# A change to a kernel

A Trainium2 kernel in Tile. Each change is traced through the code before it is run; then its result is given, and at the end why.

## The reference

~~~python
import numpy as np
def setup_inputs():
    batch, n_heads, seq_t, seq_s, channels = 8, 12, 512, 512, 64
    return {
        "x": np.random.randn(batch, n_heads, seq_t, channels).astype(np.float32),
        "y": np.random.randn(batch, n_heads, seq_s, channels).astype(np.float32),
    }
def reference(x: np.ndarray, y: np.ndarray) -> np.ndarray:
    return np.einsum('bhtc,bhsc->bhts', x, y).astype(np.float32)
import numpy as _np_drawn
_drawn = setup_inputs
def setup_inputs():
    _np_drawn.random.seed(105514959)
    return _drawn()
~~~

## The kernel

This version passes the check below.

~~~python
from contextlib import ExitStack
import concourse.bass as bass
import concourse.tile as tile
from concourse import bass_utils, mybir
from concourse._compat import with_exitstack
@with_exitstack
def kernel_body(
    ctx: ExitStack,
    tc: tile.TileContext,
    x: bass.AP,
    y: bass.AP,
    out: bass.AP,
):
    nc = tc.nc
    B, H, T, C = x.shape
    _, _, S, _ = y.shape
    P = 128
    G = 16
    Q = P // G
    R = T // Q
    NG = B * H // G
    NH = 2 * NG
    V = G // 4
    K = 8
    E = R // K
    D = 32
    SLOTS = 5
    TURNS = NH // 2
    fp32 = mybir.dt.float32
    bf16 = mybir.dt.bfloat16
    u32 = mybir.dt.uint32
    COPY = mybir.ActivationFunctionType.Copy
    assert C == 2 * D and S == T and R == 2 * D and Q * V == D
    xv = x.rearrange("b h t c -> (b h t c)").rearrange("(g p n) -> g p n", p=P, n=R * C)
    yv = y.rearrange("b h t c -> (b h t c)").rearrange("(g p n) -> g p n", p=P, n=R * C)
    ov = out.rearrange("b h t s -> (b h t s)").rearrange(
        "(o u h q n) -> o h q u n", u=2, h=V, q=Q * E, n=K * S
    )
    sb = ctx.enter_context(tc.tile_pool(name="sb", bufs=1))
    ps = ctx.enter_context(tc.tile_pool(name="ps", bufs=1, space=bass.MemoryType.PSUM))
    slots = [sb.tile([P, K * S], fp32, name=f"slot{i}") for i in range(SLOTS)]
    xks = [sb.tile([P, R, C], bf16, name=f"xk{i}") for i in range(NG - 1)]
    ybs = [[sb.tile([P, R // 2 * D], u32, name=f"yb{h}{i}") for i in range(NG - 1 + h)] for h in range(2)]
    xbs = [sb.tile([P, K * E * D], u32, name=f"xb{half}") for half in range(2)]
    xTs = [sb.tile([P, K * D * E], u32, name=f"xT{i}") for i in range(2)]
    yTs = [sb.tile([P, D * R // 2], u32, name=f"yT{i}") for i in range(2)]
    pms = [ps.tile([P, 4, S], fp32, name=f"pm{i}") for i in range(2)]
    engines = {"act": nc.scalar, "dve": nc.vector, "pool": nc.gpsimd, "pe": nc.tensor, "sp": nc.sync}
    sems, ticks, known, snaps, writer, readers = {}, {}, {e: {} for e in engines}, {}, {}, {}
    def need(name, points, known_by=None):
        best = {}
        for p, v in points:
            if known[name].get(p, 0) < v:
                best[p] = max(best.get(p, 0), v)
        for p, v in list(best.items()):
            if any(snaps[q, w].get(p, 0) >= v for q, w in best.items() if q != p):
                del best[p]
        if known_by is not None:
            assert all(p in dict(known_by) and v <= dict(known_by)[p] for p, v in best.items())
        for p, v in best.items():
            if known_by is None:
                engines[name].wait_ge(sems[p], v)
            known[name][p] = v
            for q, w in snaps[p, v].items():
                known[name][q] = max(known[name].get(q, 0), w)
    lanes = {"act": ("act", "ev"), "dve": ("dve", "tr")}
    def emit(name, make, reads=(), writes=(), dma=None, lane=None, known_by=None):
        points = [writer[r] for r in (*reads, *writes) if r in writer]
        points += [v for w in writes for v in readers.get(w, ())]
        if name == "pool" and name in ticks:
            points.append((name, ticks[name]))
        need(name, points, known_by)
        p, step = (lane or name, 1) if dma is None else (f"dma{dma}", 16)
        if p not in sems:
            sems[p] = tc.alloc_semaphore(p)
        if make is not None:
            make().then_inc(sems[p], step)
        at = (p, ticks.get(p, 0) + step)
        ticks[p] = at[1]
        snaps[at] = {**known[name], p: at[1]}
        if dma is None:
            for q in lanes.get(name, (name,)):
                snaps[at][q] = ticks.get(q, 0)
        for r in reads:
            readers.setdefault(r, []).append(at)
        for w in writes:
            writer[w], readers[w] = at, []
    made_slots, loaded = [], {}
    in_front = ["dve", "pool", "dve", "act"]
    def copy(name, dst, src, reads, writes):
        emit(
            name,
            lambda: nc.scalar.activation(dst, src, COPY)
            if name == "act"
            else engines[name].tensor_copy(dst, src),
            reads,
            writes,
        )
    def both(i):
        return [("slot", i, 0), ("slot", i, 1)]
    def slot():
        made_slots.append(len(made_slots) % SLOTS)
        return made_slots[-1]
    def load(n):
        i = loaded[n] = slot()
        emit(
            "sp",
            lambda: nc.sync.dma_start(slots[i], (yv if n % 2 else xv)[n // 2]),
            writes=both(i),
            dma=i,
        )
    def compress(n):
        i = loaded.pop(n)
        g = n // 2
        if n % 2 == 0:
            xk = g % (NG - 1)
            dst = xks[xk].rearrange("p r c -> p (r c)")
            copy("act", dst, slots[i], both(i), [("xk", xk)])
            return
        ys = slots[i].rearrange("p (r c) -> p r c", c=C)
        for half in range(2):
            b = g % (NG - 1 + half)
            yv2 = ybs[half][b].bitcast(bf16).rearrange("p (j c w) -> p j w c", j=R // 2, w=2)
            for ch in range(2):
                copy(
                    in_front[2 * half + ch],
                    yv2[ch * 64:(ch + 1) * 64],
                    ys[half * 64:(half + 1) * 64, :, ch * D:(ch + 1) * D].rearrange(
                        "p (j w) c -> p j w c", w=2
                    ),
                    both(i),
                    [("yb", half, b, ch)],
                )
    def mix(i, name, part):
        g, half = divmod(i, 2)
        ch, u = divmod(part, 2)
        lo = half * 64 + u * D
        xk = g % (NG - 1)
        xv2 = xbs[half].bitcast(bf16).rearrange("p (k e c u) -> p k e c u", k=K, e=E, u=2)
        copy(
            name,
            xv2[part * D:(part + 1) * D, :, :, :, u],
            xks[xk][lo:lo + D, :, ch * D:(ch + 1) * D].rearrange("p (e k) c -> p k e c", k=K),
            [("xk", xk)],
            [("xb", half, part)],
        )
    def transposes(i):
        g, half = divmod(i, 2)
        b = g % (NG - 1 + half)
        emit(
            "dve",
            lambda: nc.vector.transpose(
                xTs[half].rearrange("p (k r e) -> p k e r", k=K, e=E),
                xbs[half].rearrange("p (k e c) -> p k e c", k=K, e=E),
            ),
            [("xb", half, part) for part in range(4)],
            [("xT", half)],
        )
        emit(
            "dve",
            lambda: nc.vector.transpose(
                yTs[half].rearrange("p (r j) -> p j r", r=D),
                ybs[half][b].rearrange("p (j c) -> p j c", c=D),
            ),
            [("yb", half, b, ch) for ch in range(2)],
            [("yT", half)],
            lane="tr",
        )
    def products(o, k):
        evicted = 2 * o + k // 4 + 1
        emit("pe", None, [("xT", o // V % 2), ("yT", o // V % 2)], [("pm", k // 4)],
             known_by=[("ev", evicted), ("tr", o // V + 1)])
    def all_products():
        with nc.tensor.Fori(0, TURNS, 1) as t:
            for j in range(2 * V):
                half, h = divmod(j, V)
                xT = xTs[half].bitcast(bf16).rearrange("p (k h m) -> p k h m", k=K, h=V)
                yT = yTs[half].bitcast(bf16)
                if h == 0:
                    nc.tensor.wait_ge(sems["tr"], t * 2 + half + 1)
                for pm in range(2):
                    nc.tensor.wait_ge(sems["ev"], t * (4 * V) + 2 * j + pm + 1)
                    for b in range(4):
                        last = nc.tensor.matmul(
                            pms[pm][:, b, :], xT[:, 4 * pm + b, h, :], yT[:, h * S:(h + 1) * S],
                            start=True, stop=True,
                        )
                    last.then_inc(sems["pe"], 1)
    def store(o, s):
        i, h = divmod(o, V)
        emit(
            "sp",
            lambda: nc.sync.dma_start(ov[i, h], slots[s]),
            reads=both(s),
            dma=s,
        )
    def result(o, s):
        for k in range(0, K, 4):
            pm = k // 4
            products(o, k)
            emit(
                "act",
                lambda: nc.scalar.activation(
                    slots[s][:, k * S:(k + 4) * S], pms[pm].rearrange("p j s -> p (j s)"), COPY
                ),
                [("pm", pm)],
                [("slot", s, pm)],
                lane="ev",
            )
        store(o, s)
    def prepare(i):
        if i < NH:
            transposes(i)
        if i + 1 < NH:
            for part in range(4):
                mix(i + 1, "dve", part)
    with tc.tile_critical():
        sems["ev"] = tc.alloc_semaphore("ev")
        ticks["ev"] = 2
        nc.scalar.sem_inc(sems["ev"], 2)
        for g in range(SLOTS):
            load(g)
        for half, name in enumerate(("dve", "pool")):
            emit(
                name,
                lambda: engines[name].memset(xbs[half], 0.0),
                writes=[("xb", half, part) for part in range(4)],
            )
        front = []
        for n in range(2 * NG):
            if n == 11:
                result(3, slot())
            compress(n)
            mix(n // 4, "pool", n % 4)
            if n == 4:
                transposes(0)
            if n < 5:
                load(n + SLOTS)
            elif n in (6, 8):
                load(n // 2 + 7)
            elif n < 10:
                front.append(slot())
            if n > 7 and n < 11:
                result(n - 8, front[n - 8])
            if n == 9:
                transposes(1)
        prepare(2)
        for o in range(V, V * NH):
            result(o, slot())
            if o % V == V - 1:
                prepare(o // V + 2)
        all_products()
        for i, name in enumerate(("dve", "pool", "dve", "pool", "act")):
            need(name, [(f"dma{i}", ticks[f"dma{i}"])])
_INS = ['x', 'y']
_OUTS = [((8, 12, 512, 512), 'float32')]
def kernel(**inputs):
    import numpy as _np
    import concourse.bacc as _bacc
    import concourse.tile as _tile
    from concourse import mybir as _mybir
    from concourse.bass_utils import run_bass_kernel_spmd as _run
    nc = _bacc.Bacc("TRN2", target_bir_lowering=False, num_devices=1)
    arrays, args = {}, []
    for name in _INS:
        a = _np.ascontiguousarray(inputs[name])
        if a.dtype.kind in "iu":
            a = a.astype(_np.int64)
        arrays[f"in_{name}_dram"] = a
        args.append(nc.dram_tensor(f"in_{name}_dram", a.shape, _mybir.dt.from_np(a.dtype), kind="ExternalInput").ap())
    for i, (shape, dtype) in enumerate(_OUTS):
        dt = _mybir.dt.from_np(_np.dtype(dtype))
        args.append(nc.dram_tensor(f"out_{i}_dram", shape, dt, kind="ExternalOutput").ap())
    with _tile.TileContext(nc) as tc:
        kernel_body(tc, *args)
    r = _run(nc, [arrays], core_ids=[0])
    got = tuple(r.results[0][f"out_{i}_dram"] for i in range(len(_OUTS)))
    return got[0]
~~~

## The check

Each version is built for the chip and then run in the instruction-level simulator with its race detector on. The run must end, and the outputs must be finite and agree with the reference within bounds. A version can fail by a data race, a semaphore race, a deadlock, NaN or inf, wrong values, a read of memory that it has not written, or a refusal by the build. The simulator fills memory that was never written with NaN and refuses most reads of bytes that still belong to an earlier tile. Tile gives a tile its slot at its first write; tiles of one tag take their slots in the order in which the code first writes them, while other ready work may be reordered; a deadlock over slots is found when the kernel is built.

## Change 1, to the kernel above

~~~diff
--- before.py
+++ after.py
@@ -26,6 +26,7 @@
     D = 32
     SLOTS = 5
     TURNS = NH // 2
+    W = 2 * S
     fp32 = mybir.dt.float32
     bf16 = mybir.dt.bfloat16
     u32 = mybir.dt.uint32
@@ -186,11 +187,75 @@
                             start=True, stop=True,
                         )
                     last.then_inc(sems["pe"], 1)
+    def size(o):
+        return K * S - W if o == V * NH - 1 else K * S
+    def corner():
+        half, h = (NH - 1) % 2, V - 1
+        xT = xTs[half].bitcast(bf16).rearrange("p (k h m) -> p k h m", k=K, h=V)
+        yT = yTs[half].bitcast(bf16)
+        kept = [xks[1 + t].bitcast(fp32).rearrange("p r c -> p (r c)") for t in range(2)]
+        places = [(0, P, 96), (16, D, D)]
+        for t, name in enumerate(("act", "dve")):
+            lo, most, rows = places[t]
+            def make():
+                for j in range(2):
+                    for k in range(2):
+                        first = lo + j * D
+                        m = min(most, P - first)
+                        last = nc.tensor.matmul(
+                            pms[t][:m, 2 * j + k, :],
+                            xT[:, K - 2 + k, h, first:first + m],
+                            yT[:, h * S:(h + 1) * S],
+                            start=True, stop=True,
+                        )
+                return last
+            emit("pe", make, [("xT", half), ("yT", half)], [("pm", t)])
+            copy(
+                name, kept[t][:rows], pms[t].rearrange("p j s -> p (j s)")[:rows],
+                [("pm", t)], [("xk", 1 + t)],
+            )
+        dst = ov[NH - 1, h][:, :, K * S - W:].rearrange("(j e a) u n -> a u e j n", e=8, a=2)
+        dst4 = dst.rearrange("a u e j (c n) -> a u e c j n", c=4)
+        for i in range(4):
+            q, u = divmod(i, 2)
+            for eng, name, lo, hi, j in (("sp", "corner", 0, 4, 0), ("pool", "side", 5, 8, 0), ("pool", "side", 0, 8, 2)):
+                if hi - lo == 3:
+                    emit(
+                        "pool",
+                        lambda: nc.gpsimd.dma_start(
+                            xks[4][0:20:4, i, :D], xks[3][0:20:4, i, :D],
+                        ),
+                        reads=[("xk", 3)],
+                        writes=[("spare", i) if i else ("xk", 4)],
+                        dma="side",
+                    )
+                base = D * j + i
+                emit(
+                    eng,
+                    lambda: engines[eng].dma_start(
+                        dst[q, u, lo:hi, j:j + 2],
+                        kept[0][base + 4 * lo:base + 4 * hi:4].rearrange("p (j n) -> p j n", j=2)
+                        if base + 4 * hi <= P else
+                        kept[0][base + 4 * lo:base + 4 * hi - 3:4].rearrange("p (j n) -> p j n", j=2),
+                    ),
+                    reads=[("xk", 1)],
+                    dma=name,
+                )
+            for j in range(2):
+                emit(
+                    "sp",
+                    lambda: nc.sync.dma_start(
+                        dst4[q, u, 4, :, j],
+                        kept[1][i:i + 1, j * W:(j + 1) * W].rearrange("p (c n) -> p c n", c=4),
+                    ),
+                    reads=[("xk", 2)],
+                    dma="corner",
+                )
     def store(o, s):
         i, h = divmod(o, V)
         emit(
             "sp",
-            lambda: nc.sync.dma_start(ov[i, h], slots[s]),
+            lambda: nc.sync.dma_start(ov[i, h][:, :, :size(o)], slots[s][:, :size(o)]),
             reads=both(s),
             dma=s,
         )
@@ -201,7 +266,9 @@
             emit(
                 "act",
                 lambda: nc.scalar.activation(
-                    slots[s][:, k * S:(k + 4) * S], pms[pm].rearrange("p j s -> p (j s)"), COPY
+                    slots[s][:, k * S:min((k + 4) * S, size(o))],
+                    pms[pm].rearrange("p j s -> p (j s)")[:, :min(4 * S, size(o) - k * S)],
+                    COPY,
                 ),
                 [("pm", pm)],
                 [("slot", s, pm)],
@@ -250,6 +317,8 @@
             if o % V == V - 1:
                 prepare(o // V + 2)
         all_products()
+        corner()
+        need("pool", [(d, ticks[d]) for d in ("dmaside", "dmacorner")])
         for i, name in enumerate(("dve", "pool", "dve", "pool", "act")):
             need(name, [(f"dma{i}", ticks[f"dma{i}"])])
 _INS = ['x', 'y']
~~~

### Trace

1. The diff, in order.
 - `W = 2 * S` = 1024 is added.
 - `size(o)` gives 4096 − 1024 = 3072 for o = V*NH−1 = 47, else 4096.
 - `corner()` adds eight matmuls into `pms[0]`/`pms[1]`, an act copy and a dve copy into `xks[1]`, `xks[2]` viewed as fp32, DMAs on "sp" (semaphore `dmacorner`) and "pool" (`dmaside`), and DMAs from `xks[3]` to `xks[4]`.
 - `store` and `result` shorten the last result.
 - The tail calls `corner()` after `all_products()` and adds a pool `need` on both new semaphores.

2. Constants. B·H = 96, G = 16, NG = 6, NH = 12, V = 4, Q = 8, R = 64, K = 8, E = 8, TURNS = 6. `xks` has five tiles [128, 64, 64] bf16, 8192 bytes a row. As fp32 a row holds 2048 elements = 4·S. `pms[t]` is 4 banks, 2048 fp32, so `kept[t][:rows]` and the PSUM view match. SBUF gains nothing.

3. Shortened last result. For k = 4, the slot slice is 2048:min(4096, 3072) = 1024 elements, and the PSUM slice is min(2048, 3072−2048) = 1024. The store writes columns 0:3072 of `ov[11, 3]`. The omitted columns are k = 6, 7 of every row. Slot and PSUM agree.

4. Does `corner` compute the omitted values? `ov` is "o h q u n" with q = Q·E = 64, u = 2. An output partition of `slots` is therefore 2q + u in DMA order, while PSUM row m comes from `xT` column m. For o = 47: half = 11 % 2 = 1, h = 3. Main product pm = 1, b = 2, 3 reads `xT[:, 6, h]` and `xT[:, 7, h]`; `corner` reads `xT[:, K-2+k, h, first:first+m]`. The indices agree. Output row r, columns 3072:4096 holds k = 6 then 7.

5. Rows in `corner`. For t = 0: lo 0, most 128, rows 96. j = 0: first 0, m = 128, rows 0–127 in banks 0, 1. j = 1: first 32, m = min(128, 96) = 96, rows 32–127 at PSUM partitions 0–95 in banks 2, 3. The copy takes 96 rows, all written. So kept[0][p], columns j·1024.., holds output row p + 32j. For t = 1: lo 16, most 32. j = 0: rows 16–47; j = 1: first 48, rows 48–79. Copy 32 rows: kept[1][p] = row 16 + 32j + p.

6. Destination. `dst = ov[11,3][:, :, 3072:]` is q=64, u=2, n, rearranged "(j e a) u n -> a u e j n", e = 8, a = 2, so j = 4. Row = 2·(16j + 2e + a) + u = 32j + 4e + 2a + u. With i = 2q + u, the row is 32j + 4e + i.

7. The three bulk pieces per i.
 - sp, lo 0, hi 4, j 0: writes e = 0..3, j = 0, 1. Source base = i, partitions i : i+16 : 4, that is i, i+4, i+8, i+12; columns j. Row = p + 32j = 32j + 4e + i. Correct.
 - pool, 5..8, j 0: partitions i+20, i+24, i+28 (slice i+20:i+32:4). Correct.
 - pool, 0..8, j = 2: base = 64 + i; partitions 64+i … 64+i+28, that is up to 95 for i = 3. Row = 64 + i + 4e + 32j' = 32(2+j') + 4e + i. Correct. base + 32 ≤ 99, so ≤ 128 always; the else branch is never taken. Slice end 96 + i reaches past 96 though `kept[0]` has 128 partitions, so no overrun.
 Left over: e = 4, j = 0, 1: row 16 + 32j + i.

8. The small pieces: `dst4[q, u, 4, :, j]` with dst4 "a u e c j n" gives [c=4, n=256] at e = 4, j. Source `kept[1][i:i+1, j*W:(j+1)*W]` as [1, 4, 256]. kept[1][i] columns j = row 16 + 32j + i. Values are right. Shapes: destination [4, 256] against source [1, 4, 256], 1024 elements each. Does the DMA builder accept differing ranks? Similar bulk case: dst[q,u,lo:hi,j:j+2] is [4,2,1024], source [4,2,1024]; equal. In the passing code `store` writes [64, 2, 4096] from [128, 4096], a differing rank and dims that match in elements only. So rank mismatch is accepted there by element order; [1,4,256] against [4,256] is milder.

9. Lambdas capture loop variables late; does that bite? `emit` calls `make()` at once, so the values are current. `make` in `corner` likewise.

10. PE ordering. `all_products()` issues PE loop instructions; `corner` is traced after it, so its PE instructions follow. `emit("pe", make, …)` needs: writer of xT 1, yT 1 (dve lane "dve"/"tr" points), readers of ("pm", t) at the "ev" lane. `known["pe"]` was advanced by the `known_by` products to ev = 2·47 + t + 1 at most: after product 47, k = 4, ev 96 is known. Readers of pm 0 after result 47: ev tick 2 + 95 = 97; pm 1: 98. So PE waits ev ≥ 97, then ev ≥ 98. Writer of ("pm", t) is pe itself, known["pe"]["pe"] is not updated by emit, so PE waits on its own pe tick: 95, then 96; but if the ev snapshot covers pe ≥ 95 the point is dropped. Act's snapshot has known pe 95. All satisfiable.

11. xT for the last half: written by transposes(11), with tr 12 in the yT. PE knows tr 12 through `known_by` (47//4 + 1). xT's writer point ("dve", v) was covered by the tr snapshot. Fine. Does the last loop turn, t = 5, wait ev up to 5·16 + 14 + 1 + 1 = 96? Yes, and `tr` 12. The pe semaphore ends at 96; corner's two groups give 97, 98 with one increment on the last matmul. The skill page on TensorE states that matmuls complete in program order, so one increment suffices.

12. Act copy. `copy("act", kept[0][:96], …)` waits pe 97, and writes ("xk", 1): its readers are mix on dve or pool, and the previous writer act. The last mix from xk 1: g = 1 and g = 6 never occurs, so xk 1 belongs to group 1 alone; xk 0 to groups 0 and 5. Readers waits are formed by `emit`. dve copy: pe 98, readers of xk 2. dve transposes finish earlier. fp32 PSUM to fp32 SBUF, 96 and 32 partitions from 0: legal.

13. The pool semaphore. `mix(n // 4, "pool", ...)` is early. `emit("pool", …, dma="side")` first checks `name in ticks`, so pool waits for its own last compute tick. DMA points: ticks dmaside rise by 16 each. Is an unordered increment a problem? Two DMAs share a semaphore, but the only wait is at the full total.

14. Does anything wait on dmaside in the middle? The spare transfer writes ("xk", 4) for i = 0, else ("spare", i). `reads=[("xk", 3)]`. For i = 0: partitions 0:20:4, column row i, :32. For i = 1..3: key ("spare", i) is new, so no wait on readers of xk 4; but pool waited at i = 0, and later pool instructions come behind that wait. The bytes differ by index i, so writes are disjoint. Bytes of xk 3 were written by act, group 3, waited through writer at i = 0. Nobody reads xk 4 afterwards.

15. Does a DMA write to `xks[4]` meet readers? Readers of xk 4 are mixes for i = 8, 9 on dve; waited at i = 0. Writer: act compress. Covered, since `points` holds writer and readers.

16. DRAM overlap: store 47 writes columns 0:3072, corner writes 3072:4096; disjoint. Each corner element is named once: e 0–3, 5–7, 4 for j 0, 1, and all e for j 2, 3.

17. The read of `kept[0]` by DMAs: `reads=[("xk", 1)]` gives the act writer point. sp and pool wait on ("act", v). Act's lanes: `copy` without lane uses p = "act". The semaphore "act" increments on completion. Sp's wait on dve for kept[1]: ("dve", v). Good.

18. Final need. pool waits dmaside total: per i, 2 side DMAs plus 1 spare = 3; 12·16 = 192. dmacorner: per i, 1 + 2 = 3; 12·16 = 192. In `need`, could one point delete the other? snaps of dmacorner contain known["sp"], which never holds dmaside; the reverse holds too.

19. But can the removal in step 18 be right about known["pool"]? It never waited on dmaside. Both waits are emitted. The older end waits on dma0–dma4 remain; the pool ones are dma1, dma3. The last store, o = 47, sits on one slot semaphore and is waited there.

20. Descriptor legality: the SBUF partition step of 4 rows, `kept[0][i:i+16:4]`. The Trainium skill requires dim 0 to step exactly one row for compute engines only; for DMA it says the partition comes from dim 0, and here dim 0 alone steps partitions. The bitcast to fp32 before rearrange gives [128, 64, 32], row contiguous. The pool spare copy has equal dtypes, bf16, so no cast.

21. PSUM side: pm 0 t = 0 j = 1 writes 96 partitions at base 0; dve reads pm 1 while act reads pm 0, in different banks. `pms[1]` rows 0–31 only are written and read. PE's corner group 1 waits ev 98. xT, yT are not rewritten, since prepare(12) and beyond skip.

22. Weighing. The riskiest access is the spare writes under ("spare", i), closed by pool's i = 0 wait in program order, and the overwriting of `xks[1]`, closed by the readers points of `emit`. Coverage of the output closes at every row. A residual doubt lies in the rank of the small sp DMAs. The forecast is a pass.

Verdict before the run: it passes the check (chance of passing: 77 in 100).

### Result

The version passed the check.

## Why change 1 passed

A near version failed with a data race:

~~~text
RaceCondition: Single-core race (core 0)
READ(xk4_70) without proper synchronization with prior op WRITE(xk4_70) that updates dmaside to 16, but this READ only waited on dmaside >= 0. The prior op is SDMA packets on SWDGE queue 0 (qPoolDynamic) engines 0,1,2,3,4 (#0 on engine 0).
Prior Instruction I-778 :  PL DMACopy wait:S[pool]>=19 out=[dt.bfloat16@xk4_70_set:[[16384, 5], [1, 32]]] in=[dt.bfloat16@xk3_69_set:[[16384, 5], [1, 32]]] queue=qPoolDynamic mode=Copy oob_is_err=True cce_op=AluOpType.bypass single_packet=False ant_dge_precooked=False  update:S[dmaside]+=16
[cut]
~~~

From that version to this one:

~~~diff
--- before.py
+++ after.py
@@ -227,5 +227,5 @@
                         ),
                         reads=[("xk", 3)],
-                        writes=[("spare", i)],
+                        writes=[("spare", i) if i else ("xk", 4)],
                         dma="side",
                     )
~~~

The easiest place to break is the spare copy in `corner()`, a Pool-queue DMA that overwrites part of `xks[4]`. Group 4 sits in `xks[4]`, since `xk = g % (NG - 1)`, and `mix(8, ...)` and `mix(9, ...)` read it on "dve".

In the near version every spare copy was filed as `writes=[("spare", i)]`, a key with no writer or readers, so `emit` collected nothing about `xks[4]`. I-778 therefore went out on `wait:S[pool]>=19`. That is Pool's last compute tick: 1 memset, 12 mixes and 6 copies from `compress`. The message has a READ of `xk4_70` that waited only on `dmaside >= 0` after this WRITE. The reader's name is cut; likely it is a `mix` on "dve" still to come in time.

This version files the i = 0 copy under `("xk", 4)`. The rule, from the code, is `points += [v for w in writes for v in readers.get(w, ())]`. Pool must now wait for the last dve mix that read `xks[4]`; act's write of it, in `compress(8)`, both engines already knew, since `load(11)` waited for it and their copies in `compress(11)` waited for that load. The copies for i = 1 to 3 keep new keys, but they stand behind that wait on Pool's queue and write other bytes, `xks[4][0:20:4, i, :D]`. The run confirms it in the simulator; a chip is not run.

The trace in hindsight. The forecast was right. Step 15 decided it: "Readers of xk 4 are mixes for i = 8, 9 on dve; waited at i = 0", with step 14 carrying that wait to i = 1 to 3.

Step 14 has one false phrase, that act's write of xk 3 was "waited through writer at i = 0". Pool already knew that tick: `load(10)` reused slot 1 after act's `compress(6)`, `load(11)` followed on sp, and Pool's copy in `compress(11)` waited for that load, so `need` adds no act wait there. The order holds all the same. Step 13's "so pool waits for its own last compute tick" is false for this version in the same way: `transposes(2)` on dve waited for Pool's tick 19, so the dve wait at i = 0 covers it and `need` drops the pool wait.

Step 8 rested on a guess about ranks; the pass settles that [1, 4, 256] into [4, 256] builds. The counts 97, 98 and 192 stand.

To carry over. When a hand-written dependency tracker works by keys and an added DMA writes into a reused buffer, check that its first write is filed under the key the buffer's earlier readers used, and that later writes under other keys stand behind that wait on the same queue.
